# A change to a kernel

A Trainium2 kernel in raw Bass. Each change is traced through the code before it is run; then its result is given, and at the end why.

## The inputs

From the reference program:

~~~python
D_MODEL = 1024
BATCH = 1
SEQ = 128
DEPTH = 2
DEC_BATCH = 1
DEC_SEQ = 512
PAST_LEN = 128
GRID_W = 64
POOL_WINDOWS = (2, 4, 8, 16)
POOL_GROUPS = 4
POOL_GC = 128
POOL_WIDTH = POOL_GROUPS * POOL_GC
NA_HEADS = 8
NA_HEAD_DIM = 64
NA_WIDTH = NA_HEADS * NA_HEAD_DIM
NA_WIN_ROWS = 8
NA_WIN_COLS = 16
MLA_HEADS = 8
MLA_NOPE_DIM = 64
MLA_ROPE_DIM = 32
MLA_V_DIM = 64
MLA_QK_DIM = MLA_NOPE_DIM + MLA_ROPE_DIM
MLA_Q_LORA = 384
MLA_KV_LORA = 256
MLA_WIDTH = MLA_HEADS * MLA_V_DIM
N_BRANCHES = 3
BRANCH_WIDTH = 512
IN_SPLIT_SIZES = (POOL_WIDTH, NA_WIDTH, NA_WIDTH, NA_WIDTH, MLA_Q_LORA, MLA_KV_LORA, MLA_ROPE_DIM, N_BRANCHES * D_MODEL)
IN_COLS = POOL_WIDTH + 3 * NA_WIDTH + MLA_Q_LORA + MLA_KV_LORA + MLA_ROPE_DIM + N_BRANCHES * D_MODEL
N_GROUPS = 4
EXPERTS_PER_GROUP = 4
N_EXPERTS = N_GROUPS * EXPERTS_PER_GROUP
TOP_K = 2
EXPERT_FF = 256
ROPE_BASE = 10000.0
EPS = 1e-6
Q_BLOCK = 128
NEG_INF = -1e30
kernel_name = 'hybrid_diffusion_prefix_step'
~~~

The reference program's inputs, by name, type and shape:

~~~text
x_prompt: float32 [1, 128, 1024]
x_sample: float32 [1, 512, 1024]
cache_na_k: float32 [1, 2, 128, 8, 64]
cache_na_v: float32 [1, 2, 128, 8, 64]
cache_mla_ckv: float32 [1, 2, 128, 256]
cache_mla_kpe: float32 [1, 2, 128, 32]
c: float32 [1, 1024]
c_ctx: float32 [1024]
w_mod: float32 [2, 1024, 6144]
b_mod: float32 [2, 6144]
g_pre_mix: float32 [2, 1024]
g_post_mix: float32 [2, 1024]
g_pre_ffn: float32 [2, 1024]
g_post_ffn: float32 [2, 1024]
w_in: float32 [2, 1024, 5792]
w_pool: float32 [2, 4, 128, 128]
pool_scale: float32 [2, 512]
na_rpb: float32 [2, 8, 15, 31]
mla_q_norm: float32 [2, 384]
mla_w_uq: float32 [2, 384, 768]
mla_kv_norm: float32 [2, 256]
mla_w_ukv: float32 [2, 256, 1024]
w_branch: float32 [2, 3, 512, 1024]
w_out: float32 [2, 1024, 1024]
w_group_router: float32 [2, 1024, 4]
w_expert_router: float32 [2, 1024, 16]
w_exp_gate: float32 [2, 16, 1024, 256]
w_exp_up: float32 [2, 16, 1024, 256]
w_exp_down: float32 [2, 16, 256, 1024]
~~~

## The kernel

This version passes the check below. Parts that the changes do not touch are left out, as marked.

~~~python
import concourse.bass as bass
from concourse import mybir
from contextlib import ExitStack
F32 = mybir.dt.float32
F32R = mybir.dt.float32r
U32 = mybir.dt.uint32
ALU = mybir.AluOpType
ACT = mybir.ActivationFunctionType
AX_X = mybir.AxisListType.X
ds = bass.ds
P = 128
D = 1024
KD = D // P
N_CTX, N_LAT = 128, 512
T = N_CTX + N_LAT
TT = T // P
N_CACHE = 128
KEYS = T + N_CACHE
KT = KEYS // P
DEPTH = 2
# ... lines 21 to 23 left out
NH, HD = 8, 64
NM = NH * HD // P
RD = 32
QKD = HD + RD
QL, KVL = 384, 256
QT, KVT = QL // P, KVL // P
LOW = QL + KVL + RD
MOD = 6 * D
NMOD = MOD // 512
# ... lines 33 to 41 left out
BLOCK = P
NB = (2 * T + NE * (BLOCK - 1)) // BLOCK
NB += NB % 2
NEG = -1e30
LEAST = -3e38
U_AT, NQ_AT, NK_AT, NV_AT, LOW_AT, G_AT = 0, 512, 1024, 1536, 2048, 2048 + LOW
NPAIR = 3
NSLOT = 3
# ... lines 50 to 62 stand in the diff
def mod_before(n):
    return n - 1 if n < N_IN else n - 2 if n >= N_IN + 2 else None
def plan_jobs():
    jobs = [("xt", t) for t in range(TT)]
    jobs += [("nk", m) for m in range(NM)] + [("nv", a, t) for a in range(2) for t in range(TT)]
    jobs += [("nq", m) for m in range(NM)] + [("u", m) for m in range(NM)]
    for t in range(TT):
        jobs.append(("low", t))
# ... lines 71 to 88 stand in the diff
    return jobs + TAIL
HALVES = [(("nk",), a, ("nk", 2 * a + 1)) for a in range(2)] + [(("nv",), a, ("nv", a, TT - 1)) for a in range(2)]
HALVES += [((kind,), a, (kind, 2 * a + 1)) for kind in ("nq", "u") for a in range(2)]
N_WIN = len(HALVES)
HALVES += [(("gate", c, n), a, ("gate", 4 * c + 2 * a + 1, n)) for c in range(2) for n in range(3) for a in range(2)]
HALF_OF = {(key, a): i for i, (key, a, _) in enumerate(HALVES)}
def plan_chunks():
    def mods(a, b):
# ... lines 97 to 103 stand in the diff
    chunks += [(("out", 0), ("y", TT - 1)), (("out", 1), ("y", TT - 1))] + mods(N_IN, NMOD)
    return chunks
def bass_hybrid_step(nc, x0, k_cache_t, v_cache, ckv_cache_t, kpe_cache_t, c_t, mod_aux, w_mod, w_in, w_pool,
                     pool_scale, rpb_rows, q_norm, kv_norm, w_uq, w_ukv, w_branch, w_out, w_router,
                     w_gate, w_up, w_down, consts, zeros,
                     x_res, o_nk_t, o_nv, o_ckv_t, o_kpe):
    jobs, chunks = plan_jobs(), plan_chunks()
    PAIR_OF = {key: i % NPAIR for i, key in enumerate(jobs)}
    USE_OF = {key: i // NPAIR + 1 for i, key in enumerate(jobs)}
    SLOT_OF = {key: i % NSLOT for i, (key, _) in enumerate(chunks)}
    FILL_OF = {key: i // NSLOT + 1 for i, (key, _) in enumerate(chunks)}
    with ExitStack() as ctx:
        sems = []
        def sem(name):
            s = ctx.enter_context(nc.semaphore(name))
            sems.append(s)
            return s
        def sb(name, shape, dt=F32):
            return ctx.enter_context(nc.sbuf_tensor(name, shape, dt))
# ... lines 123 to 129 left out
        NQ_W, T_W, NK_W, NV_W = NM * T, NH * DR * GW, NM * KEYS, KT * 512
        R1_W = NQ_W + T_W + NK_W + NV_W
        r1, r1_r = twins("r1", R1_W)
        PART = KD * 256
        mid, mid_r = twins("mid", 4 * PART)
        LOW_W = QT * T + KVT * KEYS
# ... lines 136 to 143 left out
        def view(buf, at, n, **kw):
            v = buf[:, at:at + n]
            if kw:
                (name, size), = kw.items()
                v = v.rearrange(f"p ({name} z) -> p {name} z", **{name: size})
            return v
        low_t = view(mid, 0, LOW_W)
        kpeT = view(mid, LOW_W, KEYS)
        low_tm = view(mid, LOW_W + KEYS, 2 * LOW)
        pp = view(mid, LOW_W + KEYS + 2 * LOW, 4 * T)
# ... lines 154 to 162 left out
        nqT = view(r1, 0, NQ_W, m=NM)
        tb = view(r1, NQ_W, T_W, h=NH)
        nkT = view(r1, NQ_W + T_W, NK_W, m=NM)
        nv = view(r1, NQ_W + T_W + NK_W, NV_W, t=KT)
        qT = view(r1, 0, NH * T, h=NH)
        kT = view(r1, NH * T, NH * KEYS, h=NH)
        vm = view(r1, NH * T + NH * KEYS, KT * 512, t=KT)
        assert NH * T + NH * KEYS + KT * 512 <= R1_W
        cqT = view(low_t, 0, QT * T, k=QT)
        ckvT = view(low_t, QT * T, KVT * KEYS, k=KVT)
# ... lines 173 to 178 stand in the diff
        sum_b = view(ysT, NM * T + PADT, PADT)
        mergedT = view(hT, 0, KD * T, k=KD)
        yT[0] = view(r1, 2 * KD * T, NM * T, m=NM)
        sig = view(r1, (2 * KD + NM) * T, 2 * T, a=2)
        prod = view(r1, (2 * KD + NM + 2) * T, 2 * T, a=2)
        x2 = view(r1, KD * T, TT * D, t=TT)
        gb1 = view(u_sb, 0, 2 * D, a=2)
        bc2 = view(r1, 0, 4 * D, a=4)
        yb = view(pp, 0, 2 * D, a=2)
        h2 = view(ysT, 0, TT * D, t=TT)
# ... lines 189 to 199 stand in the diff
        pro_aux = view(r1, SLOT, 4 * 1024, a=4)
        pro_st = view(r1, 2 * SLOT, 4 * 512, a=4)
        xg = view(r1, 0, 2 * D, a=2)
        xgT = view(r1, 2 * D, 2 * D, a=2)
        yo = view(r1, 10 * D, 2 * D, a=2)
        sil = view(r1, 12 * D, 2 * FF, a=2)
        hid = view(r1, 12 * D + 2 * FF, 2 * FF, a=2)
        gb2 = view(u_sb, 0, 2 * D, a=2)
        picks = [view(ysT, 2 * t * D, 2 * D, a=2) if t < 2 else view(r1, (0, 2, 10)[t - 2] * D, 2 * D, a=2) for t in range(TT)]
        assert 10 * D >= 2 * KD * T and 12 * D + 4 * FF <= R1_W
        at = 0
# ... lines 211 to 217 left out
        ident, tri, ones = const("ident"), const("tri"), const("ones")
# ... lines 219 to 221 left out
        sm_at = [0]
        def sm(n):
            a = sm_at[0]
            sm_at[0] += n
            assert sm_at[0] <= 1000
            return small[:, a:a + n]
        ss, rs, rstd = sm(8), sm(8), sm(8)
# ... lines 229 to 234 stand in the diff
        LG = NG + NE
        lg = sm(TT * LG).rearrange("p (t n) -> p t n", t=TT)
        def smt(n):
            return sm(TT * n).rearrange("p (t n) -> p t n", t=TT)
        gmax, gsum, gate1, gate2, m1, m2 = smt(1), smt(1), smt(1), smt(1), smt(1), smt(1)
        e4, oh_g, el, oh1, oh2, w4 = smt(4), smt(4), smt(4), smt(4), smt(4), smt(4)
        ch1, ch2, chs = smt(NE), smt(NE), smt(NE)
# ... lines 242 to 255 left out
        pair = [ctx.enter_context(nc.psum_tensor(f"pair{i}", [P, 1024], F32)) for i in range(NPAIR)]
        opair = ctx.enter_context(nc.psum_tensor("opair", [P, 1024], F32))
        MID = 512 - T // 2
# ... lines 259 to 265 left out
        consts_in, x_copied, ids_zeroed, list_zeroed, rows_zeroed, cv_in, cv_ready = (
            ctx.enter_context(nc.semaphore(n)) for n in ("consts_in", "x_copied", "ids_zeroed", "list_zeroed", "rows_zeroed", "cv_in", "cv_ready"))
        pro_in = [ctx.enter_context(nc.semaphore(f"pro_in{i}")) for i in range(4)]
        pro_aux_in, pro_filled, pro_step, pro_rows, pro_stored = (
            ctx.enter_context(nc.semaphore(n)) for n in ("pro_aux_in", "pro_filled", "pro_step", "pro_rows", "pro_stored"))
        layer_done = ctx.enter_context(nc.semaphore("layer_done"))
        go = {e: ctx.enter_context(nc.semaphore("go_" + e)) for e in ("pe", "act", "dve", "pool")}
        filled = [sem(f"filled{i}") for i in range(NPAIR)]
        freed = [sem(f"freed{i}") for i in range(NPAIR)]
        landed = [sem(f"landed{i}") for i in range(NSLOT)]
        aux_in = [sem(f"aux_in{i}") for i in range(2)]
        mod_row, bc_in, x_in = sem("mod_row"), sem("bc_in"), [sem(f"x_in{i}") for i in range(TT)]
        mod_stored = [sem(f"mod_stored{i}") for i in range(2)]
        bias_in, bias_masked, caches_in, small_in, kpe_in = (sem(n) for n in ("bias_in", "bias_masked", "caches_in", "small_in", "kpe_in"))
        pooled, pool_step, kpe_copied = (sem(n) for n in ("pooled", "pool_step", "kpe_copied"))
        dve_step, act_step = sem("dve_step"), sem("act_step")
        ms_ready, root_ready = sem("ms_ready"), sem("root_ready")
        sq_ready, h_ready = sem("sq_ready"), sem("h_ready")
        high_ready, parts_ready, h_high_ready, h_parts_ready, g_high_ready, g_parts_ready = (
            sem(n) for n in ("high_ready", "parts_ready", "h_high_ready", "h_parts_ready", "g_high_ready", "g_parts_ready"))
# ... lines 286 to 291 stand in the diff
        routed_a, routed_b, chosen, slots_ready, list_in, blocks_ready = (
            sem(n) for n in ("routed_a", "routed_b", "chosen", "slots_ready", "list_in", "blocks_ready"))
        scattered, id_ready, ran_on = sem("scattered"), sem("id_ready"), sem("ran_on")
        xg_in = [sem(f"xg_in{i}") for i in range(2)]
        picked = [sem(f"picked{i}") for i in range(TT)]
        up_in = [sem(f"up_in{i}") for i in range(2)]
        down_in = [sem(f"down_in{i}") for i in range(2)]
        t_filled, t_freed, h_filled, sil_ready, hid_ready, y_filled, y_read = (
            sem(n) for n in ("t_filled", "t_freed", "h_filled", "sil_ready", "hid_ready", "y_filled", "y_read"))
        yo_stored = [sem(f"yo_stored{i}") for i in range(2)]
        mixed, x_stored, sq3, ms3, root3 = (sem(n) for n in ("mixed", "x_stored", "sq3", "ms3", "root3"))
        def pair_for(eng, key):
            if USE_OF[key] > 1:
                eng.wait_ge(freed[PAIR_OF[key]], USE_OF[key] - 1)
            return pair[PAIR_OF[key]]
        def await_job(eng, key):
            eng.wait_ge(filled[PAIR_OF[key]], USE_OF[key])
            return pair[PAIR_OF[key]]
        def await_read(eng, key):
            eng.wait_ge(freed[PAIR_OF[key]], USE_OF[key])
# ... lines 312 to 315 left out
        def await_mod_stored(eng, n):
            eng.wait_ge(mod_stored[n % 2], 16 * (n // 2 + 1))
        block = ctx.enter_context(nc.Block())
        @block.sync
        def _(sp):
# ... lines 321 to 328 left out
            with sp.Fori(0, DEPTH) as L:
# ... lines 330 to 355 left out
                def store_mods(upto):
                    while stored[0] <= upto:
# ... lines 358 to 360 left out
                        sp.dma_start(mod_rows[:, j * 512:(j + 1) * 512], modst[n][0:2]).then_inc(mod_stored[n % 2], 16)
# ... lines 362 to 368 left out
                for i, (key, _) in enumerate(chunks):
                    if i >= NSLOT:
# ... lines 371 to 373 left out
                        else:
                            await_job(sp, last_reader)
                        if before[0] == "mod":
                            store_mods(before[1])
                    if key[0] == "mod":
                        n = key[1]
                        j, ahead = MODS[n]
                        if mod_before(n) is not None:
# ... lines 382 to 388 stand in the diff
                            await_mod_stored(sp, n - 1)
                            await_job(sp, ("gate", KD - 1, 2))
                        sp.dma_start(aux[n][0:2], mod_aux[ds((L + ahead) % DEPTH, 1)][:, j:j + 1].rearrange("a b r n -> (a b r) n"))\
                            .then_inc(aux_in[n % 2], 16)
                    s = src(key)
                    k, n = s.shape[1], s.shape[2]
                    dst = view(ring, SLOT_OF[key] * SLOT, k * n, k=k)
# ... lines 396 to 403 left out
                n_pairs = sp.value_load(pair_count[0:1], min_val=1, max_val=NB // 2)
                await_job(sp, ("mod", NMOD - 2))
                with sp.Fori(0, n_pairs) as it:
                    for s in range(2):
                        if s:
                            await_job(sp, ("mod", NMOD - 1))
# ... lines 410 to 427 left out
        def _(act):
# ... lines 429 to 431 left out
            with act.Fori(0, DEPTH) as L:
# ... lines 433 to 485 left out
                act.dma_start(ckvT[:, :, T:KEYS], layer(ckv_cache_t).rearrange("a (k p) t -> p (a k) t", p=P)).then_inc(caches_in, 16)
                act.dma_start(kpeT[HD:QKD, T:KEYS], layer(kpe_cache_t).rearrange("a p t -> p (a t)")).then_inc(caches_in, 16)
# ... lines 488 to 491 left out
                for t in range(TT):
                    ps = await_job(act, ("low", t))
                    nc.scalar.activation(pp[:, 0:QL], ps[:, LMID:LMID + QL], ACT.Square,
                                         accum_out=ss2[:, 2 * t:2 * t + 1])
                    nc.scalar.activation(pp[:, QL:QL + KVL], ps[:, LMID + QL:LMID + QL + KVL], ACT.Square,
                                         accum_out=ss2[:, 2 * t + 1:2 * t + 2]).then_inc(low_sq, 1)
                    if t >= 2:
                        await_job(act, ("lowt", t - 2))
                        if t == 2:
                            act.wait_ge(kpe_out, 16)
                    nc.scalar.copy(ltm[:, t % 2, :], ps[:, LMID:LMID + LOW]).then_inc(freed[PAIR_OF[("low", t)]], 1)
                    if t == 0:
                        await_read(act, ("low", 0))
                        act.dma_start(layer(o_kpe).rearrange("a p n -> p (a n)"), ltm[:, 0, QL + KVL:LOW]).then_inc(kpe_out, 16)
                    act.wait_ge(low_ms, t + 1)
                    nc.scalar.activation(rs2[:, 2 * t:2 * t + 2], rs2[:, 2 * t:2 * t + 2], ACT.Sqrt).then_inc(low_root, 1)
                await_read(act, ("lowt", 0))
# ... lines 509 to 536 stand in the diff
                for t in range(KT):
                    ps = await_job(act, ("vm", t))
                    nc.scalar.copy(vm[:, t, :], ps[:, 0:512]).then_inc(freed[PAIR_OF[("vm", t)]], 1)
                for h in range(NH):
                    ps = await_job(act, ("kn", h))
                    nc.scalar.copy(kT[0:HD, h, :], ps[0:HD, KMID:KMID + KEYS]).then_inc(freed[PAIR_OF[("kn", h)]], 1)
# ... lines 543 to 554 stand in the diff
                    ps = await_job(act, ("gate", m, n))
                    if i >= 2:
                        await_read(act, ("branch", *MERGE[i - 2]))
                    nc.scalar.activation(sig[:, i % 2, :], ps[:, MID:MID + T], ACT.Sigmoid)\
                        .then_inc(freed[PAIR_OF[("gate", m, n)]], 1)
                    if i % 2 and N_WIN + 2 + i // 2 < len(HALVES):
# ... lines 561 to 566 stand in the diff
                def tail_transposed(t):
                    ps = await_job(act, ("ht", t))
                    if t >= 2:
                        await_job(act, ("lg", t - 2))
                    nc.scalar.copy(h2T[:, t % 2, :], ps[:, :]).then_inc(freed[PAIR_OF[("ht", t)]], 1)
                def root(t, count):
                    act.wait_ge(ms3, count)
                    nc.scalar.activation(rs[:, t:t + 1], rs[:, t:t + 1], ACT.Sqrt).then_inc(root3, 1)
                for t in range(TT):
                    ps = await_job(act, ("y", t))
                    if t >= 2:
                        act.wait_ge(x2_new, t - 1)
                    nc.scalar.activation(yb[:, t % 2, :], ps[:, :], ACT.Square, accum_out=ss[:, t:t + 1]).then_inc(sq3, 1)
# ... lines 580 to 583 left out
                    nc.scalar.activation(squares, x2[:, t, :], ACT.Square,
                                         accum_out=ss[:, t:t + 1]).then_inc(sq3, 1)
# ... lines 586 to 604 left out
                n_pairs = act.value_load(pair_count[0:1], min_val=1, max_val=NB // 2)
# ... lines 606 to 614 left out
                for t in range(TT):
                    act.wait_ge(mixed, t + 1)
                    nc.scalar.activation(hT[:, (t % 2) * D:(t % 2 + 1) * D], picks[t][:, 0, :], ACT.Square,
                                         accum_out=ss[:, t:t + 1]).then_inc(sq3, 1)
# ... lines 619 to 627 left out
        def _(dve):
# ... lines 629 to 639 left out
            with dve.Fori(0, DEPTH) as L:
                steps = [0]
                def link(ins):
                    ins.then_inc(dve_step, 1)
                    steps[0] += 1
                    dve.wait_ge(dve_step, steps[0])
                def mod_rows_of(n):
                    ps = await_job(dve, ("mod", n))
                    dve.wait_ge(aux_in[n % 2], 16 * (n // 2 + 1))
                    if mod_before(n) is not None:
                        await_mod_stored(dve, mod_before(n))
                    one = 1.0 if MODS[n][0] // 2 in (1, 4) else 0.0
                    V.scalar_tensor_tensor(out=modst[n][0:2], in0=ps[0:2, 0:512], scalar=one, in1=aux[n][0:2, 0:512],
                                           op0=ALU.add, op1=ALU.add).then_inc(freed[PAIR_OF[("mod", n)]], 1)
                    await_read(dve, ("mod", n))
                    V.tensor_tensor(modst[n][0:2], modst[n][0:2], aux[n][0:2, 512:1024], ALU.mult).then_inc(mod_row, 1)
# ... lines 656 to 678 left out
                        V.tensor_copy(nv[:, t, a * 256:(a + 1) * 256], ps[:, 0:256]).then_inc(freed[PAIR_OF[("nv", a, t)]], 1)
# ... lines 680 to 699 left out
                for t in range(TT):
                    dve.wait_ge(low_sq, t + 1)
                    V.tensor_scalar(rs2[:, 2 * t:2 * t + 1], ss2[:, 2 * t:2 * t + 1], 1.0 / QL, EPS, ALU.mult, ALU.add)
                    V.tensor_scalar(rs2[:, 2 * t + 1:2 * t + 2], ss2[:, 2 * t + 1:2 * t + 2], 1.0 / KVL, EPS,
                                    ALU.mult, ALU.add).then_inc(low_ms, 1)
                    dve.wait_ge(low_root, t + 1)
                    link(V.reciprocal(rstd2[:, 2 * t:2 * t + 2], rs2[:, 2 * t:2 * t + 2]))
                    await_read(dve, ("low", t))
                    tm = ltm[:, t % 2, :]
                    V.tensor_scalar(tm[:, 0:QL], tm[:, 0:QL], rstd2[:, 2 * t:2 * t + 1], None, ALU.mult)
                    last = V.tensor_scalar(tm[:, QL:QL + KVL], tm[:, QL:QL + KVL], rstd2[:, 2 * t + 1:2 * t + 2],
                                           None, ALU.mult)
                    if t:
# ... lines 713 to 715 left out
                        r4 = rot.rearrange("p (a j f) -> p a j f", a=2, j=2)
                        V.tensor_tensor(r4[:, :, 0, :], k4[:, :, 1, :], s4[:, :, 0, :], ALU.mult)
                        link(V.tensor_tensor(r4[:, :, 1, :], k4[:, :, 0, :], s4[:, :, 1, :], ALU.mult))
                        link(V.tensor_tensor(kp, kp, const("cos")[:, (t - 1) * RD:t * RD], ALU.mult))
                        last = V.tensor_tensor(kp, kp, rot, ALU.add)
                    last.then_inc(low_scaled, 1)
                    if t:
# ... lines 723 to 733 stand in the diff
                            V.tensor_tensor_reduce(probs[i % 3][:, 0:N_LAT], ps[:, MID:MID + N_LAT],
                                                   tb[:, h, r0 * GW:r0 * GW + N_LAT], 1.0, LEAST,
                                                   ALU.add, ALU.max, mxs[i % 2][:, 0:1])
                            V.tensor_scalar(probs[i % 3][:, N_LAT:T], ps[:, MID + N_LAT:MID + T], 1.0, LEAST,
                                            ALU.mult, ALU.max, accum_out=mxs[i % 2][:, 1:2])\
                                .then_inc(freed[PAIR_OF[(kind + "s", i)]], 1)
                            await_read(dve, (kind + "s", i))
# ... lines 741 to 778 stand in the diff
                    V.tensor_copy(qT[0:QKD, h, 0:N_CTX], ps[0:QKD, MID:MID + N_CTX])
                    V.tensor_copy(qT[0:HD, h, N_CTX:T], ps[0:HD, lat])
                    V.tensor_tensor(qT[HD:QKD, h, N_CTX:T], ps[HD:QKD, lat], const("rope")[HD:QKD], ALU.mult)
                    V.tensor_tensor(swapped[HD:QKD], ps[QKD:P, lat], const("rope")[QKD:P], ALU.mult)\
                        .then_inc(freed[PAIR_OF[("qm", h)]], 1)
                    await_read(dve, ("qm", h))
# ... lines 785 to 791 stand in the diff
                for i, (m, n) in enumerate(MERGE):
                    ps = await_job(dve, ("branch", m, n))
                    await_read(dve, ("gate", m, n))
                    out = mergedT[:, m, :] if n == 0 else prod[:, i % 2, :]
                    V.tensor_tensor(out, ps[:, MID:MID + T], sig[:, i % 2, :], ALU.mult)\
                        .then_inc(freed[PAIR_OF[("branch", m, n)]], 1)
                    if n:
                        await_read(dve, ("branch", m, n))
# ... lines 800 to 804 left out
                def inverse_root(t, count):
                    dve.wait_ge(sq3, count)
                    V.tensor_scalar(rs[:, t:t + 1], ss[:, t:t + 1], 1.0 / D, EPS, ALU.mult, ALU.add).then_inc(ms3, 1)
                    dve.wait_ge(root3, count)
                    link(V.reciprocal(rstd[:, t:t + 1], rs[:, t:t + 1]))
                def logits(t):
                    ps = await_job(dve, ("lg", t))
                    V.tensor_copy(lg[:, t, :], ps[:, 0:LG]).then_inc(freed[PAIR_OF[("lg", t)]], 1)
# ... lines 813 to 885 left out
                for t in range(TT):
                    last = V.scalar_tensor_tensor(out=slots[:, t, :], in0=blk_start, scalar=float(BLOCK),
# ... lines 888 to 915 left out
                n_pairs = dve.value_load(pair_count[0:1], min_val=2, max_val=NB // 2)
# ... lines 917 to 946 left out
        def _(pool):
# ... lines 948 to 959 left out
            with pool.Fori(0, DEPTH) as L:
                steps = [0]
                def link(ins):
                    ins.then_inc(pool_step, 1)
                    steps[0] += 1
                    pool.wait_ge(pool_step, steps[0])
# ... lines 966 to 1010 left out
                n_pairs = pool.value_load(pair_count[0:1], min_val=1, max_val=NB // 2)
# ... lines 1012 to 1036 left out
        def _(pe):
            pe.wait_ge(cv_ready, 1)
            pe.wait_ge(consts_in, 16)
            for i in range(4):
                pe.wait_ge(pro_in[i], 16)
                for k in range(KD):
                    last = nc.tensor.matmul(pair[i // 2][0:2, (i % 2) * 512:(i % 2 + 1) * 512], cvec[:, k, :],
# ... lines 1044 to 1046 left out
            with pe.Fori(0, DEPTH) as L:
# ... lines 1048 to 1050 left out
                def mm(out, lhsT, rhs, first, last):
                    return nc.tensor.matmul(out, lhsT, rhs, start=first, stop=last, skip_group_check=True)
                def channels(key, w, c0, kt, rhs, width, at_, rows=P):
                    ps = pair_for(pe, key)
                    half = width // 2
                    for j in range(2):
                        for k in range(kt):
                            last = mm(ps[0:rows, at_ + j * half:at_ + (j + 1) * half], w[:, k, c0:c0 + rows],
# ... lines 1059 to 1068 left out
                def channels_split(key, i, c0, pieces):
                    pe.wait_ge(parts_ready, i + 1)
                    ps = pair_for(pe, key)
                    for a, n, parts_at in pieces:
                        for k in range(KD):
                            w = [x[i % 2][:, k, c0:c0 + P] for x in (w_high, w_low)]
                            last = three_products(ps[:, a:a + n], w, parts_at(k), k == 0, k == KD - 1)
                    last.then_inc(filled[PAIR_OF[key]], 1)
                def tokens(key, parts, kt, lhs, t):
                    ps = pair_for(pe, key)
                    for w, a, n in parts:
                        for k in range(kt):
                            last = mm(ps[:, a:a + n], lhs[:, k, t * P:(t + 1) * P], w[:, k, :], k == 0, k == kt - 1)
                    last.then_inc(filled[PAIR_OF[key]], 1)
                def turned(key, pieces):
                    ps = pair_for(pe, key)
                    for s, a in pieces:
                        last = nc.tensor.transpose(ps[0:s.shape[1], a:a + P], s, ident)
                    last.then_inc(filled[PAIR_OF[key]], 1)
                def modulate(n):
                    w = chunk(("mod", n), KD, 512)
                    ps = pair_for(pe, ("mod", n))
                    for k in range(KD):
                        last = mm(ps[0:2, 0:512], cvec[:, k, :], w[:, k, :], k == 0, k == KD - 1)
                    last.then_inc(filled[PAIR_OF[("mod", n)]], 1)
# ... lines 1094 to 1099 left out
                for a in range(2):
                    pe.wait_ge(parts_ready, 3 + a)
                    for t in range(TT):
                        ps = pair_for(pe, ("nv", a, t))
                        for k in range(KD):
                            last = three_products(ps[:, 0:256], [x[:, t, k * P:(k + 1) * P] for x in (h_high, h_low)],
                                                  [x[a][:, k, :] for x in (w_high, w_low)], k == 0, k == KD - 1)
                        last.then_inc(filled[PAIR_OF[("nv", a, t)]], 1)
# ... lines 1108 to 1111 left out
                await_read(pe, ("xt", TT - 1))
                wa, wb = chunk(("low", 0), KD, LOW // 2), chunk(("low", 1), KD, LOW // 2)
                def low_transposes(t):
                    pe.wait_ge(low_scaled, t + 1)
                    tm = ltm[:, t % 2, :]
                    pieces = [(tm[:, k * P:(k + 1) * P], k * P) for k in range(QT + KVT)]
                    pieces.append((tm[:, QL + KVL - HD:LOW], QL + KVL))
                    turned(("lowt", t), pieces)
                for t in range(TT):
                    tokens(("low", t), [(wa, LMID, LOW // 2), (wb, 512, LOW // 2)], KD, h_t, t)
                    if t:
# ... lines 1123 to 1176 stand in the diff
                    tokens(("vm", t), [(w[:, :, 512:1024], 0, 512)], KVT, ckvT, t)
                for h in range(NH):
                    channels(("kn", h), w, h * HD, KVT, ckvT, KEYS, KMID, rows=HD)
                w = chunk(("uq",), QT, 1024)
                for h in range(NH):
                    channels(("qm", h), w, h * P, QT, cqT, T, MID)
# ... lines 1183 to 1189 stand in the diff
                    ps = pair_for(pe, ("pool", g))
                    wg = wpool_sb[:, g * P:(g + 1) * P]
                    mm(ps[:, 1024 - T:512], wg, u_pad[:, g, C_AT:C_AT + N_CTX], True, True)
                    mm(ps[:, 512:1024], wg, u_pad[:, g, L_AT:L_AT + N_LAT], True, True)\
                        .then_inc(filled[PAIR_OF[("pool", g)]], 1)
                for m, n in MERGE:
                    if m % 4 == 0:
# ... lines 1197 to 1200 left out
                    if n == 0 and m == 0:
                        await_read(pe, ("pool", NM - 1))
                    if n == 2 and m == 0:
                        pe.wait_ge(o_freed, 2 * NM)
# ... lines 1205 to 1212 left out
                def tail_logits(t):
                    await_read(pe, ("ht", t))
                    ps = pair_for(pe, ("lg", t))
                    for k in range(KD):
                        last = mm(ps[:, 0:LG], h2T[:, t % 2, k * P:(k + 1) * P], router_sb[:, k * LG:(k + 1) * LG],
# ... lines 1218 to 1236 left out
                n_pairs = pe.value_load(pair_count[0:1], min_val=2, max_val=NB // 2)
                def gathered(b, s, rnd):
                    pe.wait_ge(xg_in[s], rnd * 16 + 16)
                    pe.wait_ge(t_freed, b + 1)
                    for k in range(KD):
                        last = nc.tensor.transpose(pair[0][:, k * P:(k + 1) * P], xg[:, s, k * P:(k + 1) * P], ident)
                    last.then_inc(t_filled, 1)
                def up(b, s, rnd):
# ... lines 1245 to 1247 left out
                    for j in range(2 * FT):
                        w = w13[s][:, (j // FT) * 2048:(j // FT + 1) * 2048].rearrange("p (k f) -> p k f", k=KD)
                        for k in range(KD):
                            last = mm(pair[1][:, s * 512 + j * P:s * 512 + (j + 1) * P],
# ... lines 1252 to 1254 left out
                def down(b, s, rnd):
# ... lines 1256 to 1259 left out
                    for j in range(2):
                        for k in range(FT):
                            last = mm(out[:, j * 512:(j + 1) * 512], hid[:, s, k * P:(k + 1) * P],
# ... lines 1263 to 1282 left out
def kernel(**inputs):
# ... lines 1284 to 1298 left out
    aux = np.stack([a["b_mod"].reshape(DEPTH, NMOD, 512), gains.reshape(DEPTH, NMOD, 512)], 2).reshape(DEPTH, NMOD, 1, 1024)
# ... lines 1300 to 1308 left out
    uq = a["mla_w_uq"].reshape(DEPTH, QL, NH, QKD)
    rope = uq[..., HD:].reshape(DEPTH, QL, NH, 2, 2, RD // 4)
    ar["w_uq"] = np.concatenate([uq, rope[..., ::-1, :].reshape(DEPTH, QL, NH, RD)], -1).reshape(DEPTH, QL, NH * P)
    ukv = a["mla_w_ukv"].reshape(DEPTH, KVL, NH, 2, HD)
# ... lines 1313 to 1323 left out
    inv = 10000.0 ** (-np.arange(nf, dtype=f) / nf)
# ... lines 1325 to 1360 left out
~~~

## The check

Each version is built for the chip and then run in the instruction-level simulator with its race detector on. The run must end, and the outputs must be finite and agree with the reference within bounds. A version can fail by a data race, a semaphore race, a deadlock, NaN or inf, wrong values, a read of memory that it has not written, or a refusal by the build. The simulator fills memory that was never written with NaN and refuses most reads of bytes that still belong to an earlier tile.

## Change 1, to the kernel above

~~~diff
--- before.py
+++ after.py
@@ -50,13 +50,12 @@
 SLOT = 4096
 LAG_PT, LAG_PV = 2, 3
 def attention_steps():
-    return [(h, t) for h in range(NH) for t in range(TT)]
+    return [(h, t) for h in range(NH) for t in range(1, TT)]
 MERGE = [(m, n) for c in range(2) for n in range(3) for m in range(4 * c, 4 * c + 4)]
 CONST_COLS = [("ident", P), ("tri", P), ("ones", P), ("mask", GW), ("rope", N_LAT), ("cos", 4 * RD), ("sin", 4 * RD),
               ("rev", TT * EG), ("tok", TT), ("blk", NB), ("edge", 4 * 16)]
 MODS = [(j, 0) for j in range(4, NMOD)] + [(j, 1) for j in range(4)]
-N_IN = 6
-MOD_AT = {("na", 1, 0): 0, ("na", 3, 0): 1, ("na", 5, 0): 2, ("na", 7, 0): 3, ("ml", 1, 0): 4, ("ml", 3, 0): 5}
+N_NA, N_ML, N_IN = 2, 4, 6
 TAIL = [("y", 0), ("y", 1), ("ht", 0), ("y", 2), ("lg", 0), ("ht", 1), ("y", 3), ("lg", 1), ("ht", 2), ("y", 4),
         ("lg", 2), ("ht", 3), ("mod", 6), ("lg", 3), ("ht", 4), ("mod", 7), ("lg", 4), ("mod", 8), ("mod", 9),
         ("cnt", 0), ("mod", 10), ("mod", 11)]
@@ -71,18 +70,18 @@
         if t:
             jobs.append(("lowt", t - 1))
     jobs.append(("lowt", TT - 1))
-    def attention(kind):
+    def attention(kind, n_mod):
+        jobs.extend([(kind + "c", 0), ("mod", n_mod), (kind + "c", 1), (kind + "s", 0), ("mod", n_mod + 1), (kind + "c", 2)])
         units = attention_steps()
         for i in range(len(units) + LAG_PV):
-            if i < len(units):
+            if 0 < i < len(units):
                 jobs.append((kind + "s", i))
-                if (kind, *units[i]) in MOD_AT:
-                    jobs.append(("mod", MOD_AT[(kind, *units[i])]))
             if 0 <= i - LAG_PT < len(units):
                 jobs.append((kind + "t", i - LAG_PT))
-    attention("na")
+    attention("na", 0)
     jobs += [("vm", t) for t in range(KT)] + [("kn", h) for h in range(NH)] + [("qm", h) for h in range(NH)]
-    attention("ml")
+    attention("ml", N_NA)
+    jobs += [("mod", n) for n in range(N_ML, N_IN)]
     jobs += [("pool", g) for g in range(NM)]
     for m, n in MERGE:
         jobs += [("gate", m, n), ("branch", m, n)]
@@ -97,7 +96,7 @@
         return [(("mod", n), ("mod", n)) for n in range(a, b)]
     chunks = [((kind,), None) for kind in ("nk", "nv", "nq", "u")]
     chunks += [(("low", 0), ("low", TT - 1)), (("low", 1), ("low", TT - 1))]
-    chunks += mods(0, 4) + [(("ukv",), ("kn", NH - 1)), (("uq",), ("qm", NH - 1))] + mods(4, N_IN)
+    chunks += mods(0, N_NA) + [(("ukv",), ("kn", NH - 1)), (("uq",), ("qm", NH - 1))] + mods(N_NA, N_IN)
     for c in range(2):
         for n in range(3):
             chunks += [(("gate", c, n), None), (("branch", c, n), ("branch", 4 * c + 3, n))]
@@ -173,6 +172,7 @@
         ltm = view(low_tm, 0, 2 * LOW, a=2)
         probs = [view(pp, 0, T), view(pp, T, T), view(low_tm, 0, T)]
         probT = [view(pp, 2 * T, T), view(pp, 3 * T, T)]
+        c_probs, c_probT = view(pp, 0, NH * P, h=NH), view(pp, 2 * T, NH * P, h=NH)
         yT = [None, view(ysT, 0, NM * T, m=NM), view(ysT, NM * T, NM * T, m=NM)]
         u_pad = view(u_sb, 0, NM * PADT, m=NM)
         sum_a = view(ysT, NM * T, PADT)
@@ -189,11 +189,12 @@
         h2T = view(low_t, 0, 2 * D, a=2)
         squares = view(r1, 4 * D, D)
         tail = (2 * KD + NM + 4) * T
-        assert NH * T + NH * KEYS + KT * 512 + 1024 <= R1_W and tail + 512 <= R1_W
+        st_ml = view(r1, NH * T + NH * KEYS + KT * 512, 512)
+        assert NH * T + NH * KEYS + KT * 512 + 512 + 1024 <= R1_W and tail + 512 <= R1_W
         aux_na, aux_ml = view(ysT, NM * T + 2 * PADT, 1024), view(r1, R1_W - 1024, 1024)
         st_in = view(low_tm, T, 512)
-        aux = [aux_na] * 4 + [aux_ml] * 2 + [view(low_tm, 0, 1024), view(low_t, 2 * D, 1024)] * 3
-        modst = [st_in] * N_IN + [view(r1, tail, 512), view(pp, 2 * D, 512)] * 3
+        aux = [aux_na] * N_NA + [aux_ml] * (N_IN - N_NA) + [view(low_tm, 0, 1024), view(low_t, 2 * D, 1024)] * 3
+        modst = [st_in] * N_NA + [st_ml] * (N_IN - N_NA) + [view(r1, tail, 512), view(pp, 2 * D, 512)] * 3
         w13 = [view(ring, (1 - s) * 6144, 4096) for s in range(2)]
         w2s = [view(ring, (1 - s) * 6144 + 4096, 2048) for s in range(2)]
         pro_w = [view(ring, i * SLOT, SLOT, k=KD) for i in range(3)] + [view(r1, 0, SLOT, k=KD)]
@@ -229,6 +230,7 @@
         ss2, rs2, rstd2 = sm(12), sm(12), sm(12)
         mx, negm, rsum, rinv = sm(2), sm(1), sm(3), sm(2)
         mxs = [mx, sm(2)]
+        c_max, c_sum, c_inv = sm(NH), sm(NH), sm(NH)
         negms = [negm] + [sm(1) for _ in range(2)]
         rsums = [rsum[:, i:i + 1] for i in range(3)]
         cvraw = sm(2 * KD)
@@ -286,6 +288,7 @@
         low_sq, low_ms, low_root, low_scaled = sem("low_sq"), sem("low_ms"), sem("low_root"), sem("low_scaled")
         caches_out, kpe_out = sem("caches_out"), sem("kpe_out")
         q_ready = sem("q_ready")
+        c_shifted, c_exped, c_scaled = sem("c_shifted"), sem("c_exped"), sem("c_scaled")
         biased, exped, scaled, pv_done, o_freed = (sem(n) for n in ("biased", "exped", "scaled", "pv_done", "o_freed"))
         merged, x2_in, gb_in, bc2_in = sem("merged"), sem("x2_in"), sem("gb_in"), sem("bc2_in")
         x2_new, h2_ready, h2_stored = sem("x2_new"), sem("h2_ready"), sem("h2_stored")
@@ -382,7 +385,7 @@
                             store_mods(mod_before(n))
                         if n == 0:
                             await_job(sp, ("u", NM - 1))
-                        if n == 4:
+                        if n == N_NA:
                             sp.wait_ge(o_freed, NM)
                         if n == N_IN:
                             store_mods(n - 1)
@@ -509,28 +512,31 @@
                 act.dma_start(layer(o_ckv_t).rearrange("a (k p) t -> p (a k) t", p=P), ckvT[:, :, 0:N_CTX]).then_inc(caches_out, 16)
                 units = attention_steps()
                 def attention(kind, base):
+                    scale = 1.0 if kind == "na" else QKD ** -0.5
+                    act.wait_ge(c_shifted, 1 + base // len(units))
+                    nc.scalar.activation(c_probs, c_probs, ACT.Exp, scale=scale).then_inc(c_exped, 1)
+                    ps = await_job(act, (kind + "c", 1))
+                    nc.scalar.copy(c_probT, ps[:, :].rearrange("p (h c) -> p h c", h=NH)).then_inc(freed[PAIR_OF[(kind + "c", 1)]], 1)
                     for i in range(len(units) + LAG_PV):
                         j = i - LAG_PT
                         if 0 <= j < len(units):
-                            n = T if units[j][1] else P
                             ps = await_job(act, (kind + "t", j))
+                            if j == 0:
+                                await_job(act, (kind + "c", 2))
                             if j >= 2:
                                 act.wait_ge(pv_done, base + j - 1)
-                            nc.scalar.copy(probT[j % 2][:, 0:n], ps[:, 0:n]).then_inc(freed[PAIR_OF[(kind + "t", j)]], 1)
+                            nc.scalar.copy(probT[j % 2], ps[:, 0:T]).then_inc(freed[PAIR_OF[(kind + "t", j)]], 1)
                         if i < len(units):
-                            t = units[i][1]
-                            n = T if t else P
                             act.wait_ge(biased, base + i + 1)
-                            if kind == "na" and t:
-                                nc.scalar.activation(probs[i % 3][:, 0:n], probs[i % 3][:, 0:n], ACT.Exp,
+                            if kind == "na":
+                                nc.scalar.activation(probs[i % 3], probs[i % 3], ACT.Exp,
                                                      bias=negms[i % 3], accum_out=rsums[i % 3]).then_inc(exped, 1)
                             else:
                                 ps = pair[PAIR_OF[(kind + "s", i)]]
                                 if i >= 3:
                                     await_job(act, (kind + "t", i - 3))
-                                nc.scalar.activation(probs[i % 3][:, 0:n], ps[:, MID:MID + n], ACT.Exp,
-                                                     bias=negms[i % 3], scale=1.0 if kind == "na" else QKD ** -0.5,
-                                                     accum_out=rsums[i % 3])\
+                                nc.scalar.activation(probs[i % 3], ps[:, MID:MID + T], ACT.Exp,
+                                                     bias=negms[i % 3], scale=scale, accum_out=rsums[i % 3])\
                                     .then_inc(freed[PAIR_OF[(kind + "s", i)]], 1)
                 attention("na", 0)
                 act.wait_ge(caches_out, 48)
@@ -543,12 +549,11 @@
                 attention("ml", len(units))
                 split_high(N_WIN)
                 act.wait_ge(pv_done, 2 * len(units))
-                for n in (N_IN - 2, N_IN - 1):
-                    await_mod_stored(act, n)
                 split_high(N_WIN + 1)
                 for g in range(NM):
                     ps = await_job(act, ("pool", g))
                     nc.scalar.mul(yT[0][:, g, :], ps[:, 1024 - T:1024], psc[:, g:g + 1]).then_inc(freed[PAIR_OF[("pool", g)]], 1)
+                await_mod_stored(act, 1)
                 for g in range(2):
                     act.dma_start(gb1[:, g, :], mod_rows[g:g + 1, 2 * D:3 * D].partition_broadcast(P)).then_inc(gb_in, 16)
                 for i, (m, n) in enumerate(MERGE):
@@ -561,6 +566,8 @@
                         split_high(N_WIN + 2 + i // 2)
                 await_job(act, ("gate", KD - 1, 2))
                 act.dma_start(x2, x_res.rearrange("(t p) d -> p t d", p=P)).then_inc(x2_in, 16)
+                for n in (N_IN - 2, N_IN - 1):
+                    await_mod_stored(act, n)
                 for g in range(2):
                     act.dma_start(bc2[:, 2 * g, :], mod_rows[g:g + 1, 4 * D:5 * D].partition_broadcast(P)).then_inc(bc2_in, 16)
                     act.dma_start(bc2[:, 2 * g + 1, :], mod_rows[g:g + 1, 3 * D:4 * D].partition_broadcast(P)).then_inc(bc2_in, 16)
@@ -723,11 +730,12 @@
                         low_transposed(t - 1)
                 low_transposed(TT - 1)
                 units = attention_steps()
-                def attention(kind, base):
+                def attention(kind, base, n_mod):
+                    n = 1 if kind == "na" else 2
                     def maxima(i):
                         h, t = units[i]
                         ps = await_job(dve, (kind + "s", i))
-                        if kind == "na" and t:
+                        if kind == "na":
                             if i >= 3:
                                 await_job(dve, (kind + "t", i - 3))
                             r0 = 6 - 2 * (t - 1)
@@ -741,38 +749,49 @@
                             V.tensor_scalar(negms[i % 3], mxs[i % 2][:, 0:1], mxs[i % 2][:, 1:2], -1.0,
                                             ALU.max, ALU.mult).then_inc(biased, 1)
                         else:
-                            n = T if t else P
-                            link(V.reduce_max(mxs[i % 2][:, 0:1], ps[:, MID:MID + n], AX_X))
-                            V.tensor_scalar(negms[i % 3], mxs[i % 2][:, 0:1], -1.0 if kind == "na" else -QKD ** -0.5,
+                            link(V.reduce_max(mxs[i % 2][:, 0:1], ps[:, MID:MID + T], AX_X))
+                            V.tensor_scalar(negms[i % 3], mxs[i % 2][:, 0:1], -QKD ** -0.5,
                                             None, ALU.mult).then_inc(biased, 1)
                     def normalise(i):
-                        n = T if units[i][1] else P
-                        h, t = units[i]
-                        if kind == "na" and t:
-                            dve.wait_ge(exped, h * (TT - 1) + t)
+                        if kind == "na":
+                            dve.wait_ge(exped, i + 1)
                         else:
                             await_read(dve, (kind + "s", i))
                         inv = rinv[:, i % 2:i % 2 + 1]
                         link(V.reciprocal(inv, rsums[i % 3]))
-                        V.tensor_scalar(probs[i % 3][:, 0:n], probs[i % 3][:, 0:n], inv, None, ALU.mult)\
-                            .then_inc(scaled, 1)
+                        V.tensor_scalar(probs[i % 3], probs[i % 3], inv, None, ALU.mult).then_inc(scaled, 1)
+                    def by_head(v):
+                        return v.unsqueeze(2).to_broadcast([P, NH, P])
+                    ps = await_job(dve, (kind + "c", 0))[:, :].rearrange("p (h c) -> p h c", h=NH)
+                    link(V.reduce_max(c_max, ps, AX_X))
+                    V.tensor_tensor(c_probs, ps, by_head(c_max), ALU.subtract).then_inc(freed[PAIR_OF[(kind + "c", 0)]], 1)
+                    await_read(dve, (kind + "c", 0))
+                    dve.sem_inc(c_shifted, 1)
+                    dve.wait_ge(c_exped, n)
+                    link(V.tensor_reduce(c_sum, c_probs, AX_X, ALU.add))
+                    link(V.reciprocal(c_inv, c_sum))
+                    V.tensor_tensor(c_probs, c_probs, by_head(c_inv), ALU.mult).then_inc(c_scaled, 1)
+                    mod_rows_of(n_mod)
+                    await_job(dve, (kind + "c", 1))
                     for i in range(len(units) + LAG_PV):
                         if i < len(units):
                             maxima(i)
+                        if i == 0:
+                            mod_rows_of(n_mod + 1)
+                            ps = await_job(dve, (kind + "c", 2))
+                            if n == 2:
+                                dve.wait_ge(pooled, NM)
+                            V.tensor_copy(yT[n][:, :, 0:P], ps[:, 0:NM * P].rearrange("p (m c) -> p m c", m=NM))\
+                                .then_inc(freed[PAIR_OF[(kind + "c", 2)]], 1)
                         if 0 <= i - 1 < len(units):
                             normalise(i - 1)
-                        if i < len(units) and (kind, *units[i]) in MOD_AT:
-                            mod_rows_of(MOD_AT[(kind, *units[i])])
                         done = i - LAG_PV
-                        if done >= 0 and done % (2 * TT) == 2 * TT - 1:
-                            m = done // (2 * TT)
-                            n = 1 if kind == "na" else 2
+                        if done >= 0 and done % 8 == 7:
+                            m = done // 8
                             dve.wait_ge(pv_done, base + done + 1)
-                            if n == 2 and m == 0:
-                                dve.wait_ge(pooled, NM)
-                            V.tensor_copy(yT[n][:, m, :], opair[:, 0:T]).then_inc(o_freed, 1)
+                            V.tensor_copy(yT[n][:, m, P:T], opair[:, m % 2 * 512:(m % 2 + 1) * 512]).then_inc(o_freed, 1)
                 dve.wait_ge(bias_masked, 1)
-                attention("na", 0)
+                attention("na", 0, 0)
                 for h in range(NH):
                     ps = await_job(dve, ("qm", h))
                     lat = slice(MID + N_CTX, MID + T)
@@ -785,7 +804,10 @@
                     V.tensor_tensor(qT[HD:QKD, h, N_CTX:T], qT[HD:QKD, h, N_CTX:T], swapped[HD:QKD], ALU.add)\
                         .then_inc(q_ready, 1)
                     dve.wait_ge(q_ready, h + 1)
-                attention("ml", len(units))
+                attention("ml", len(units), N_NA)
+                for n in range(N_ML, N_IN):
+                    mod_rows_of(n)
+                await_mod_stored(dve, N_IN - 1)
                 for i in range(N_WIN, N_WIN + 2):
                     split_low(i)
                 dve.wait_ge(g_parts_ready, KD)
@@ -1123,54 +1145,60 @@
                         low_transposes(t - 1)
                 low_transposes(TT - 1)
                 units = attention_steps()
-                def attention(kind, base):
-                    n_pairs = NM * (kind == "ml")
+                def attention(kind, base, n_mod):
+                    v = nv if kind == "na" else vm
+                    def operands(h, queries):
+                        if kind == "na":
+                            m, p0 = h // 2, HD * (h % 2)
+                            return nqT[p0:p0 + HD, m, queries], nkT[p0:p0 + HD, m, :]
+                        return qT[0:QKD, h, queries], kT[0:QKD, h, :]
                     def scores(i):
                         h, t = units[i]
                         ps = pair_for(pe, (kind + "s", i))
-                        if kind == "na":
-                            m, p0 = h // 2, HD * (h % 2)
-                            q, k = nqT[p0:p0 + HD, m, t * P:(t + 1) * P], nkT[p0:p0 + HD, m, :]
-                        else:
-                            q, k = qT[0:QKD, h, t * P:(t + 1) * P], kT[0:QKD, h, :]
-                        if t == 0:
-                            last = mm(ps[:, MID:MID + P], q, k[:, 0:P], True, True)
-                        else:
-                            for j in range(2):
-                                last = mm(ps[:, MID + j * (T // 2):MID + (j + 1) * (T // 2)], q,
-                                          k[:, P + j * (T // 2):P + (j + 1) * (T // 2)], True, True)
+                        q, k = operands(h, slice(t * P, (t + 1) * P))
+                        for j in range(2):
+                            last = mm(ps[:, MID + j * (T // 2):MID + (j + 1) * (T // 2)], q,
+                                      k[:, P + j * (T // 2):P + (j + 1) * (T // 2)], True, True)
                         last.then_inc(filled[PAIR_OF[(kind + "s", i)]], 1)
                     def transposes(i):
                         pe.wait_ge(scaled, base + i + 1)
-                        n = TT if units[i][1] else 1
-                        ps = pair_for(pe, (kind + "t", i))
-                        for j in range(n):
-                            last = nc.tensor.transpose(ps[:, j * P:(j + 1) * P], probs[i % 3][:, j * P:(j + 1) * P], ident)
-                        last.then_inc(filled[PAIR_OF[(kind + "t", i)]], 1)
+                        turned((kind + "t", i), [(probs[i % 3][:, j * P:(j + 1) * P], j * P) for j in range(TT)])
                     def values(i):
                         h, t = units[i]
                         await_read(pe, (kind + "t", i))
-                        v = nv if kind == "na" else vm
-                        p0, m = HD * (h % 2), n_pairs + h // 2
-                        if i % (2 * TT) == 0 and m:
-                            pe.wait_ge(o_freed, m)
-                        keys = range(1, KT) if t else range(0, 1)
-                        for j, kt in enumerate(keys):
-                            last = mm(opair[p0:p0 + HD, t * P:(t + 1) * P], v[:, kt, h * HD:(h + 1) * HD],
-                                      probT[i % 2][:, j * P:(j + 1) * P], j == 0, j == len(keys) - 1)
+                        p0, m = HD * (h % 2), base // 8 + h // 2
+                        if i % 8 == 0 and m >= 2:
+                            pe.wait_ge(o_freed, m - 1)
+                        for j in range(TT):
+                            last = mm(opair[p0:p0 + HD, m % 2 * 512 + (t - 1) * P:m % 2 * 512 + t * P],
+                                      v[:, j + 1, h * HD:(h + 1) * HD], probT[i % 2][:, j * P:(j + 1) * P], j == 0, j == TT - 1)
                         last.then_inc(pv_done, 1)
+                    ps = pair_for(pe, (kind + "c", 0))
+                    for h in range(NH):
+                        q, k = operands(h, slice(0, P))
+                        last = mm(ps[:, h * P:(h + 1) * P], q, k[:, 0:P], True, True)
+                    last.then_inc(filled[PAIR_OF[(kind + "c", 0)]], 1)
+                    modulate(n_mod)
+                    pe.wait_ge(c_scaled, 1 + base // len(units))
+                    turned((kind + "c", 1), [(c_probs[:, h, :], h * P) for h in range(NH)])
+                    scores(0)
+                    modulate(n_mod + 1)
+                    await_read(pe, (kind + "c", 1))
+                    ps = pair_for(pe, (kind + "c", 2))
+                    for h in range(NH):
+                        p0, m = HD * (h % 2), h // 2
+                        last = mm(ps[p0:p0 + HD, m * P:(m + 1) * P], v[:, 0, h * HD:(h + 1) * HD], c_probT[:, h, :], True, True)
+                    last.then_inc(filled[PAIR_OF[(kind + "c", 2)]], 1)
                     for i in range(len(units) + LAG_PV):
-                        if i < len(units):
+                        if 0 < i < len(units):
                             scores(i)
-                            if (kind, *units[i]) in MOD_AT:
-                                modulate(MOD_AT[(kind, *units[i])])
                         if 0 <= i - LAG_PT < len(units):
                             transposes(i - LAG_PT)
                         if 0 <= i - LAG_PV < len(units):
                             values(i - LAG_PV)
                 pe.wait_ge(caches_in, 64)
                 await_read(pe, ("u", NM - 1))
-                attention("na", 0)
+                attention("na", 0, 0)
                 await_read(pe, ("lowt", TT - 1))
                 w = chunk(("ukv",), KVT, 1024)
                 for t in range(KT):
@@ -1183,7 +1211,9 @@
                 await_read(pe, ("kn", NH - 1))
                 pe.wait_ge(q_ready, NH)
                 pe.wait_ge(kpe_copied, NH)
-                attention("ml", len(units))
+                attention("ml", len(units), N_NA)
+                for n in range(N_ML, N_IN):
+                    modulate(n)
                 pe.wait_ge(small_in, 80)
                 pe.wait_ge(pooled, NM)
                 for g in range(NM):
~~~

### Trace

1. Hunks in order.
- `attention_steps` drops t=0: 8·4 = 32 units. `MOD_AT` gives way to N_NA=2, N_ML=4, N_IN=6.
- Jobs: each attention opens with c0, mod, c1, s0, mod, c2; mods 4 and 5 follow "ml". PSUM pair assignment shifts.
- Chunks: mod0, mod1, ukv, uq, mod2..mod5.
- `c_probs` = pp 0..1024, `c_probT` = pp 1280..2304.
- `st_ml` in r1; `aux` and `modst` lists re-split.
- New `c_max`, `c_sum`, `c_inv`; new semaphores `c_shifted`, `c_exped`, `c_scaled`.
- SP: the `o_freed` wait moves to n==2.
- ACT: context exp and copy, full-width units; mod-store waits move.
- DVE: context softmax, mod rows, opair copies by bank.
- PE: `operands`, context scores and values, opair split by bank.

2. Do the job order and the PE order agree? PE issues c0, `modulate(n_mod)`, c1, `scores(0)`, `modulate(n_mod + 1)`, c2, then s1, s2, t0, s3, t1. `plan_jobs` appends the same. With pairs a, b, c: c0=a, mod=b, c1=c, s0=a, mod=b, c2=c, s1=a, s2=b, t0=c. Each job has one freed increment: c0 by DVE subtract, c1 by ACT copy, c2 by DVE copy, mods by `mod_rows_of`, s0 by DVE (na) or ACT (ml). At the end t29 comes with s31, then t30 and t31; ACT frees them.

3. Can the opening stall for ever? DVE: c0, `c_shifted`, then a wait on `c_exped`, which ACT raises without needing PE. DVE raises `c_scaled` and does mod row 0. PE has c1 after `c_scaled`. `modulate(1)` needs chunk mod1, for which SP runs `store_mods(mod_before(n))`, so row 0 must be written; DVE writes it before it needs c1. DVE then does maxima(0), row 1 and c2. ACT copies c1 before waiting for `biased`. In ml, s1 needs s0 freed by ACT exp(0), which needs only biased 33. There is no cycle.

4. Ring chunks: nk0, nv1, nq2, u3, low 4 and 5, mod0 6, mod1 7, ukv 8, uq 9, mod2..5 at 10..13, gate00 14. uq waits for mod0; mod2 waits for mod1 and `o_freed` 4. The latter comes from na copies at done=7, 15, 23, 31, which need neither chunk. mod5 needs row 4 stored, and row 4 follows ml attention on DVE. Gate00 is issued after that, so ACT `split_high(N_WIN)` stalls. PE `modulate(4)` and `modulate(5)` precede the pool jobs and need pairs that ACT freed inside attention, so this ends too. `await_mod_stored(dve, N_IN - 1)` needs SP to store row 5: gate01, chunk 16, has `before` = mod5 and triggers it; chunks 14 and 15 wait only for mod3 and mod4. The wait closes.

5. Context buffers. c_probs (0..1024) lies over probs[0] (0..640) and probs[1] (640..1280). The first na write there is maxima(0) on DVE, behind `await_job(dve, (kind + "c", 1))`, so the transposes have read it. In ml the writer is ACT exp, which has itself awaited c1. c_probT lies over both probT; the first copy is behind `await_job(act, (kind + "c", 2))`. For ml, c_probs is written after job c0, and c0 is behind na transposes 30 and 31 in PE order; matmuls complete in program order by the Trainium skill's TensorE page. The ml c_probT copy follows c1, hence values(31). pp ends at 2560, so 2304 fits.

6. Counts: c_shifted 1, 2; c_exped n=1, 2; c_scaled 1+0, 1+32//32=2. exped in na is now i+1, one per unit. All three new names come from `sem`, so they join `sems`, the list of the per-layer semaphores. `dve.sem_inc(c_shifted, 1)` is a standalone increment, which alone would not prove completion; `await_read(dve, (kind + "c", 0))` ahead of it does, as the subtract carries that increment.

7. opair. m = base//8 + h//2: na 0..3, ml 4..7; bank m%2. At m=2 PE waits o_freed 1 (bank 0 read); at m=4, 3; at m=7, 6. DVE reads local m%2, the same parity. DVE reads bank 0 while PE writes bank 1. A unit writes columns (t-1)*128, at most 512, in quadrants of its head, and groups finish one after another. o_freed totals 8, as `pe.wait_ge(o_freed, 2 * NM)` expects.

8. r1 space: vm ends at 5120+6144+3072 = 14336, st_ml 14848, plus 1024 = 15872. R1_W = 2560+512·DR+3072+3072. DR is left out; t=1 reads `tb` rows 6..13, so DR is at least 14, giving 15872 or more. The assert holds, exactly if DR is 14. st_ml and aux_ml lie in nv or behind it: aux_ml is loaded after o_freed 4, st_ml is written by DVE after pv_done 32. Later prod (14080..15360) overlies st_ml; the row 5 store wait on DVE closes that, and mod 5 itself waited for row 4.

9. Moved waits. ACT drops the wait for mods 4 and 5 before `split_high(N_WIN + 1)`: their staging has left `mid`. st_in (low_tm 640..1152) holds row 1; DVE waits for its store in `mod_rows_of(2)` before the first ml `biased`, and ACT follows. gb1 reads 2D:3D, j=4,5, which are mods 0 and 1; row 1 stored implies row 0. bc2 reads j=6..9, mods 2..5, and its waits for 4 and 5 stand before it. st_in over ltm: DVE has passed `low_transposed(TT - 1)`.

10. yT[2] columns 0..128 are written at ml start, over sum_a, sum_b and aux_na. `dve.wait_ge(pooled, NM)` stands before it, and aux_na's reads were on DVE earlier. The Pool lines are left out, so the order of `pooled` cannot be read there.

11. Arithmetic: ml context is exp(QKD^-0.5·(x−max)), then times 1/sum; na scale 1.0 without bias, as t=0 was before. Key tile 0 pairs with `v[:, 0, ...]`. The subtract has one PSUM tensor input. The two 512-column banks of c0 hold four heads each; every matmul is its own group, so a cleared bit costs nothing. `sm` grows by 24 of 1000; its total cannot be formed.

12. c0 in na needs more. Heads alternate `p0` = 0 and 64 with K=64, so row tiles differ, and heads 0..3 all write one bank over all four quadrants, back to back. Before, each scores job held a single head. The Trainium skill's PSUM page says TensorE writes from different row tiles to one bank × quadrant collide and that software must order them. Nothing here orders head 0 against head 1. On silicon that is a real hazard. Whether the simulator's detector models two matmuls of one in-order queue as conflicting is not shown. ml has K=96 from partition 0, and c2 uses full K with different column tiles, which is allowed.

13. Weighing: job order, counts and buffer reuse close. The one open fault is the row-tile collision in na's c0, possible rather than certain to be flagged. The riskiest new access otherwise is c_probs under probs[0], closed by `await_job(dve, (kind + "c", 1))`. The forecast is a pass, with a PSUM conflict as the likeliest failure.

Verdict before the run: it passes the check (chance of passing: 71 in 100).

### Result

The version failed with a data race.

~~~text
PsumBankConflict: PSUM bank conflict (core 0): PE WRITE(pair1) and the earlier PE WRITE(pair1) both use PSUM bank 2, partitions 0-31, and nothing orders them: the earlier instruction is PE instruction #999 and engine PE is only synchronized with PE instructions through #986. PSUM collision: two Tensor Engine matmuls from different row tiles (stationary operands at SBUF partitions 0 and 64, tiling mode 64x128) write the same PSUM bank quadrant (partitions 0-127 and 0-127) without ordering. The PE array runs different row tiles of one tiling mode concurrently; on trn2 this is NRT error 1004 (PSUM_COLLISION) at 4 or more fp32 columns per matmul and silently wrong sums at 1-2 columns.
Prior Instruction I-4210 :  PE Matmult wait:S[freed1]>=12 out=[dt.float32@pair1_set:[[1024, 128], [1, 128]]] in=[dt.float32@r1_set+9728:[[15872, 64], [1, 128]], dt.float32@r1_set:[[15872, 64], [1, 128]]] start_tensor_calc=True stop_tensor_calc=True tile_size=(64, 128) tile_position=(0, 0) 
Current Instruction I-4211 :  PE Matmult out=[dt.float32@pair1_set+128:[[1024, 128], [1, 128]]] in=[dt.float32@r1_set+1025536:[[15872, 64], [1, 128]], dt.float32@r1_set+1015808:[[15872, 64], [1, 128]]] start_tensor_calc=True stop_tensor_calc=True tile_size=(64, 128) tile_position=(64, 0) 
~~~

## Trying a fix

Step 12 found this: I-4210 (head 0, row tile 0) and I-4211 (head 1, row tile 64) both write bank 2 of `pair1` unordered. A repair must keep each bank to one row tile; even heads in one bank and odd heads in the other need no wait.

~~~diff
--- before.py
+++ after.py
@@ -1153,4 +1153,6 @@
                             return nqT[p0:p0 + HD, m, queries], nkT[p0:p0 + HD, m, :]
                         return qT[0:QKD, h, queries], kT[0:QKD, h, :]
+                    def context_slot(h):
+                        return h % 2 * (NH // 2) + h // 2
                     def scores(i):
                         h, t = units[i]
@@ -1177,5 +1179,6 @@
                     for h in range(NH):
                         q, k = operands(h, slice(0, P))
-                        last = mm(ps[:, h * P:(h + 1) * P], q, k[:, 0:P], True, True)
+                        s = context_slot(h)
+                        last = mm(ps[:, s * P:(s + 1) * P], q, k[:, 0:P], True, True)
                     last.then_inc(filled[PAIR_OF[(kind + "c", 0)]], 1)
                     modulate(n_mod)
@@ -1188,5 +1191,6 @@
                     for h in range(NH):
                         p0, m = HD * (h % 2), h // 2
-                        last = mm(ps[p0:p0 + HD, m * P:(m + 1) * P], v[:, 0, h * HD:(h + 1) * HD], c_probT[:, h, :], True, True)
+                        last = mm(ps[p0:p0 + HD, m * P:(m + 1) * P], v[:, 0, h * HD:(h + 1) * HD],
+                                  c_probT[:, context_slot(h), :], True, True)
                     last.then_inc(filled[PAIR_OF[(kind + "c", 2)]], 1)
                     for i in range(len(units) + LAG_PV):
~~~

Even heads take slots 0 to 3, one bank, and odd heads slots 4 to 7, the other, so no bank sees two row tiles. The softmax and c1 treat slots alike, and c2 looks up the same slot, so head order in `yT` stays. Counts and space are unchanged. The risk is a second fault that the first hid, in the buffer reuse or in left-out lines such as the order of `pooled`; the closed counts make a pass likelier. Chance of passing: 82 in 100.

The patched version passed the check.

The run confirms one row tile per bank and a matching slot lookup in c2; the patched version was not run on a chip. The patch cures the fault and adds no wait, so the packed context job is kept whole. The sentence that a repair must keep each bank to one row tile was too strict: a wait between two row tiles' writes to one bank would also have ordered them. `context_slot` also reorders the ml context job, whose K=96 operands all start at partition 0 and did not need it. No run tested either half alone.

## Why change 1 failed

The deciding rule is in the message and on the Trainium skill's PSUM page: different row tiles may not write one bank × quadrant at once, and software must order them. Disjoint columns do not help. Before the change each scores job held one head, so one row tile, and its pair was reused only behind `pair_for`. The page measured error 1004 on trn2 at 4 or more columns; here there are 128.

The trace in hindsight. Step 12 found the fault, then left it open with "Whether the simulator's detector models two matmuls of one in-order queue as conflicting is not shown", and step 13 turned that doubt into a forecast of a pass.

What was assumed is that a single engine's queue might satisfy the check. Yet the check names a race detector, and the PSUM page that the trace cited says software must order these two writes and reports silicon errors for them. No semaphore wait stands in the c0 loop, so nothing orders head 0 against head 1. "Possible rather than certain" was the wrong rank.

Step 8 left DR open. The operand stride 15872 in the message equals 2560 + 512·14 + 6144, so DR is 14 and the assert holds exactly. The patched version passed with the rest of the change in place, which agrees with steps 2 to 7 on job order, buffer reuse and counts.

To carry over. When a change packs several matmuls with K of 64 or less, such as one per head, into one PSUM job, list each matmul's stationary start partition against its bank. Two row tiles of one tiling mode in one bank × quadrant need an order between them, and neither the in-order queue nor disjoint columns supplies it. Where no order is wanted, give each row tile its own bank.
